# A change to a kernel

A Trainium2 kernel in Tile for eight cores. Each change is traced through the code before it is run; then its result is given, and at the end why.

## The inputs

From the reference program:

~~~python
D_MODEL = 1024
BATCH = 1
SEQ = 2048
DEPTH = 1
CTX_LEN = 256
GRID_W = 64
D_FOURIER = 512
N_FOURIER_GROUPS = 4
FOURIER_GROUP = D_FOURIER // N_FOURIER_GROUPS
D_RET = 512
N_RET_HEADS = 4
RET_HEAD_DIM = D_RET // N_RET_HEADS
D_MIX = D_FOURIER + D_RET
IN_SPLITS = (D_FOURIER, 2 * D_FOURIER, 2 * D_FOURIER + D_RET,
             2 * D_FOURIER + 2 * D_RET, 2 * D_FOURIER + 3 * D_RET)
D_IN = 2 * D_FOURIER + 4 * D_RET
RET_CHUNK = 128
ROPE_BASE = 10000.0
QK_SCALE = RET_HEAD_DIM ** -0.5
EPS = 1e-6
kernel_name = "hymba_fnet_retnet_prefix_dit_block"
_drawn_inputs = setup_float32
def setup_float32(seed: int = 0) -> dict:
    key = jax.random.key(0)
    ks = jax.random.split(key, 16)
    n = jax.random.normal
    base_gamma = 1.0 - 2.0 ** (-5.0 - np.arange(N_RET_HEADS, dtype=np.float32))
    base_logit = jnp.asarray(np.log(base_gamma / (1.0 - base_gamma)), jnp.float32)
    return {
        "x": n(ks[0], (BATCH, SEQ, D_MODEL), jnp.float32),
        "c": n(ks[1], (BATCH, D_MODEL), jnp.float32),
        "ctx": n(ks[2], (BATCH, CTX_LEN, D_MODEL), jnp.float32),
        "c_ctx": n(ks[3], (D_MODEL,), jnp.float32),
        "w_ada": n(ks[4], (DEPTH, D_MODEL, 3 * D_MODEL), jnp.float32) * (0.5 * D_MODEL ** -0.5),
        "b_ada": n(ks[5], (DEPTH, 3 * D_MODEL), jnp.float32) * 0.01,
        "g_pre": 1.0 + 0.02 * n(ks[6], (DEPTH, D_MODEL), jnp.float32),
        "g_post": 1.0 + 0.02 * n(ks[7], (DEPTH, D_MODEL), jnp.float32),
        "w_in": n(ks[8], (DEPTH, D_MODEL, D_IN), jnp.float32) * D_MODEL ** -0.5,
        "w_fourier": n(ks[9], (DEPTH, N_FOURIER_GROUPS, FOURIER_GROUP, FOURIER_GROUP), jnp.float32) * FOURIER_GROUP ** -0.5,
        "decay_logit": base_logit[None, None, :] + 0.05 * n(ks[10], (DEPTH, 2, N_RET_HEADS), jnp.float32),
        "ret_gn_gain": 1.0 + 0.02 * n(ks[11], (DEPTH, D_RET), jnp.float32),
        "w_out": n(ks[12], (DEPTH, D_MIX, D_MODEL), jnp.float32) * D_MIX ** -0.5,
    }
def setup_float32(seed=0):
    import zlib
    import numpy as np
    out = dict(_drawn_inputs(seed))
    spreads = {}
    factors = {'b_ada': 4.183, 'g_pre': 5.489, 'g_post': 8.0, 'ret_gn_gain': 8.0}
    for name, (base, spread) in spreads.items():
        noise = np.random.default_rng([zlib.crc32(name.encode()), seed]).standard_normal(out[name].shape)
        drawn = base * np.exp(spread * noise) if base else spread * noise
        out[name] = __import__('jax').numpy.asarray(drawn.astype(out[name].dtype))
    for name, factor in factors.items():
        out[name] = (out[name] * factor).astype(out[name].dtype)
    return out
def setup_inputs():
    return {k: jnp.asarray(v).astype(jnp.bfloat16) for k, v in setup_float32(0).items()}
~~~

## The kernel

This version passes the check below.

~~~python
import contextlib
import math
import numpy as np
import ml_dtypes
from concourse import mybir, bass
from concourse.libnrt import PhysicalAddress, get_dma_mask_from_physical, logical_to_physical_core_id
BF = mybir.dt.bfloat16
F32 = mybir.dt.float32
ACT = mybir.ActivationFunctionType
ALU = mybir.AluOpType
ENG = mybir.EngineType
GROUP = [list(range(8))]
EPS = 1e-6
DEPTH = 3
def input_shard_spec():
    ax = ("core_a", "core_b", "hbm")
    return {"w_ada": (None, None, ax), "b_ada": (None, ax)}
def _chunk(r):
    return r // 2 + 8 * (r % 2)
def _consts():
    bf = ml_dtypes.bfloat16
    p = np.arange(128)
    dft = np.zeros((8, 128, 4, 2, 129), np.float32)
    phase = np.zeros((8, 128, 2, 2, 66), np.float32)
    li = np.concatenate([np.arange(0, 129, 2), np.arange(1, 128, 2)])
    for r in range(8):
        n = 128 * np.arange(4)[None, :, None] + p[:, None, None]
        l = 128 * _chunk(r) + li
        ang = np.pi * (((2 * n + 1) * l[None, None, :]) % 4096) / 2048
        dft[r, :, :, 0, :] = np.cos(ang)
        dft[r, :, :, 1, :] = np.sin(ang)
        for a, part in enumerate((l[:65], l[65:])):
            phase[r, :, 0, a, :len(part)] = np.cos(np.pi * part / 2048)
            phase[r, :, 1, a, :len(part)] = np.sin(np.pi * part / 2048)
    inv = 10000.0 ** (-np.arange(32, dtype=np.float32) / 32)
    rot = np.zeros((8, 128, 2, 2, 128), np.float32)
    for r in range(8):
        for t in range(2):
            pos = 128 * (15 - _chunk(r) if t else _chunk(r)) + p
            ar = (pos // 64)[:, None] * inv[None, :]
            ac = (pos % 64)[:, None] * inv[None, :]
            rot[r, :, t, 0, :] = np.concatenate([np.cos(ar), np.cos(ar), np.cos(ac), np.cos(ac)], 1)
            rot[r, :, t, 1, :] = np.concatenate([-np.sin(ar), np.sin(ar), -np.sin(ac), np.sin(ac)], 1)
    a128 = 2 * np.pi * ((p[:, None] * p[None, :]) % 128) / 128
    cm = np.concatenate([np.eye(128), np.cos(a128) / 512, -np.sin(a128) / 512], 1)
    d = p[None, :] - p[:, None]
    cols = np.stack([127 - p, p, 255 - p, p, 127 - p, 128 + p], 1)
    cd = np.concatenate([np.maximum(d, 0), np.maximum(-d, 0),
                         np.broadcast_to(p + 1, (128, 128)), np.broadcast_to(128 - p, (128, 128))], 1)
    dp = np.concatenate([dft.reshape(8, 128, 1032), phase.reshape(8, 128, 264)], 2)
    return dp.astype(bf), rot.reshape(8, 128, 512).astype(bf), np.concatenate([cm, cols], 1).astype(bf), cd.astype(bf)
def kernel(tc, ins, outs):
    nc = tc.nc
    x, ctx = ins["x"][0], ins["ctx"][0]
    w_ada, b_ada = ins["w_ada"][0], ins["b_ada"][0]
    w_in, w_out = ins["w_in"][0], ins["w_out"][0]
    out = outs[0][0]
    dft_np, rot_np, cm_np, cd_np = _consts()
    cd_d = nc.inline_tensor(cd_np, name="cd_tab")
    dft_d = nc.inline_tensor(dft_np, name="dft_tab")
    rot_d = nc.inline_tensor(rot_np, name="rot_tab")
    cm_d = nc.inline_tensor(cm_np, name="cm_tab")
    with tc.sbuf_pool(name="sb", bufs=1) as sb, tc.sbuf_pool(name="wk", bufs=2) as wk, \
            tc.psum_pool(name="ps", bufs=1) as ps, \
            tc.manual_schedule(engines={ENG.PE, ENG.Activation, ENG.DVE, ENG.Pool, ENG.SP}):
        def pa(name, shape=(128, 512), dt=F32):
            return ps.tile(list(shape), dt, name=name, tag="a", bufs=6)
        def pt(name, shape, dt=BF):
            return ps.tile(list(shape), dt, name=name, tag="t", bufs=2)
        cs = sb.tile([128, 8, 2], BF, name="cs")
        cst = sb.tile([128, 2, 8], BF, name="cst")
        wa = sb.tile([128, 8, 384], BF, name="wa", tag="s1")
        cm = sb.tile([128, 262], BF, name="cm")
        cd = sb.tile([128, 512], BF, name="cd")
        vrow = sb.tile([32, 128], BF, name="vrow")
        dl = sb.tile([128, 2, 4], BF, name="dl")
        xt = sb.tile([128, 2, 1024], BF, name="xt")
        ct = sb.tile([128, 1, 1024], BF, name="ct", tag="ct")
        wpair = [sb.tile([128, 2, 8, 512], BF, name="w%d" % i, tag="w%d" % i) for i in range(3)]
        W_V, W_K, W_F, W_Q, W_FG, W_RG = (wpair[0][:, 0], wpair[0][:, 1], wpair[1][:, 0], wpair[1][:, 1],
                                          wpair[2][:, 0], wpair[2][:, 1])
        wo = sb.tile([128, 8, 1024], BF, name="wo")
        wc = sb.tile([128, 8, 256], BF, name="wc", tag="wcz")
        dftp = sb.tile([128, 1296], BF, name="dftp")
        dft = dftp[:, 0:1032].rearrange("p (a b c) -> p a b c", a=4, b=2)
        phase = dftp[:, 1032:1296].rearrange("p (s a l) -> p s a l", s=2, a=2)
        rot = sb.tile([128, 2, 2, 128], BF, name="rot")
        wf = sb.tile([128, 4, 128], BF, name="wf")
        eps = sb.tile([128, 1], F32, name="eps")
        lnsc = sb.tile([128, 1], F32, name="lnsc")
        warm = sb.tile([128, 1], F32, name="warm")
        adall = sb.tile([128, 8, 6], F32, name="adall")
        rb1 = sb.tile([128, 8, 2, 128], BF, name="rb1")
        rb2 = sb.tile([128, 8, 2, 128], BF, name="rb2")
        fe = sb.tile([128, 8, 4, 256], BF, name="fe")
        hTp = sb.tile([128, 8, 256], BF, name="hTp")
        cin = sb.tile([128, 2, 64], F32, name="cin")
        idt = sb.tile([128, 128], BF, name="idt")
        zz = sb.tile([128, 512], BF, name="zz", tag="zz")
        mhalf = sb.tile([128, 4], F32, name="mhalf")
        stack = contextlib.ExitStack()
        nc.gpsimd.memset(vrow[:], 0.0)
        nc.vector.memset(zz[:], 0.0)
        nc.vector.memset(eps[:], EPS)
        nc.vector.memset(mhalf[:], -0.5)
        nc.vector.memset(lnsc[:], -0.5 * math.log(128.0))
        apid = nc.scalar.partition_id()
        row0 = apid // 2 * 128 + (apid % 2) * 1024
        nc.scalar.dma_start(out=xt[:, 0, :], in_=x[bass.ds(row0, 128), :])
        nc.gpsimd.dma_start(out=vrow[20:23, :], in_=b_ada.rearrange("(a f) -> a f", f=128))
        nc.gpsimd.dma_start(out=vrow[0:8, :], in_=ins["g_pre"][0].rearrange("(a f) -> a f", f=128))
        nc.gpsimd.dma_start(out=vrow[8:16, :], in_=ins["g_post"][0].rearrange("(a f) -> a f", f=128))
        nc.gpsimd.dma_start(out=dl[:].rearrange("p a b -> p (a b)"), in_=ins["decay_logit"][0].rearrange("a b -> (a b)").partition_broadcast(128))
        nc.gpsimd.dma_start(out=vrow[24:28, :], in_=ins["ret_gn_gain"][0].rearrange("(a f) -> a f", f=128))
        sb1 = sb.tile([128, 8, 2, 128], BF, name="sb1", tag="sbx")
        nc.scalar.activation(warm[:], eps[:], ACT.Exp)
        ccx = stack.enter_context(tc.collective(replica_groups=GROUP, shared_outs=[adall[:], rb1[:], fe[:], rb2[:], hTp[:], cin[:]], sems=6))
        inflight = []
        def load(o, i, after=None):
            dma = nc.sync.dma_start(out=o, in_=i)
            deps = []
            if len(inflight) >= DEPTH + 6:
                deps.append(inflight[-DEPTH].ins.name)
            if after is not None:
                deps.append(after.ins.name)
            for d in deps:
                tc.add_manual_dep(dma.ins, d, mybir.DependencyInfo(mybir.DependencyClass.Sync, mybir.DependencyReason.DATA))
            inflight.append(dma)
        wav = w_ada.rearrange("(p j) n -> p j n", p=128)
        load(wa[:, 0:4], wav[:, 0:4])
        nc.sync.dma_start(out=cst[:, 0, :], in_=ins["c"][0].rearrange("(p j) -> p j", p=128))
        nc.sync.dma_start(out=cst[:, 1, :], in_=ins["c_ctx"].rearrange("(p j) -> p j", p=128))
        load(idt[:], cm_d[:, 0:128])
        load(wa[:, 4:8], wav[:, 4:8])
        pid = nc.sync.partition_id()
        nc.sync.dma_start(out=xt[:, 1, :], in_=x[bass.ds(1920 - (pid // 2 * 128 + (pid % 2) * 1024), 128), :])
        win = w_in.rearrange("(k p) n -> p k n", p=128)
        def load_w(o, col, after=None, halves=(0, 1)):
            for h in halves:
                load(o[:, 4 * h:4 * h + 4], win[:, 4 * h:4 * h + 4, col:col + 512], after if h == halves[0] else None)
        load(W_V[:, 0:2], win[:, 0:2, 2048:2560])
        load(W_V[:, 2:4], win[:, 2:4, 2048:2560])
        def loads_a(ada_done):
            load_w(W_V, 2048, ada_done, halves=(1,))
            load(cm[:], cm_d[:, 128:390])
            load_w(W_K, 1536)
            load(wf[:], ins["w_fourier"][0].rearrange("g c d -> c g d"))
            load(ct[:, 0, :], ctx[bass.ds((pid % 2) * 128, 128), :])
            nc.sync.dma_start(out=rot[:].rearrange("p a b c -> p (a b c)"), in_=rot_d[bass.ds(pid, 1)][0])
            nc.sync.dma_start(out=cd[:], in_=cd_d[:, :])
            load(W_F[:, :, 0:256], win[:, :, bass.ds((pid % 2) * 256, 256)])
            load_w(W_Q, 1024)
            load_w(W_FG, 512, halves=(0,))
        def loads_b(sb1_done, fsd_done, f_done):
            load(dftp[:], dft_d[bass.ds(pid, 1)][0], sb1_done)
            load_w(W_FG, 512, fsd_done, halves=(1,))
            load_w(W_RG, 2560, f_done, halves=(0,))
        def loads_c(scan_done):
            load_w(W_RG, 2560, scan_done, halves=(1,))
            wov = w_out.rearrange("(k p) n -> p k n", p=128)
            for h in range(4):
                load(wo[:, 2 * h:2 * h + 2], wov[:, 2 * h:2 * h + 2])
        def filler(n):
            fl = pa("fl")
            for _ in range(n):
                nc.tensor.matmul(fl[:], zz[:, 0:128], zz[:], start=True, stop=True)
        ident = idt[:]
        def row_stats(src, name):
            ss = sb.tile([128, 1], F32, name=name + "ss")
            j0 = wk.tile([128, 1024], BF, name="j0", tag="junk", bufs=1)
            for t in range(1):
                nc.scalar.activation(j0[:], src[:, t, :], ACT.Square, scale=1.0 / 32, accum_out=ss[:, t:t + 1])
            return ss
        def row_rstd(ss):
            nc.gpsimd.tensor_scalar(ss[:], ss[:], EPS, None, ALU.add)
            nc.gpsimd.tensor_tensor(ss[:], ss[:], mhalf[:, 0:1], ALU.pow)
        def normalize(src, ss, name):
            xn = sb.tile([128, 1, 1024], BF, name=name + "xn", tag="xn")
            nc.vector.tensor_scalar(xn[:, 0, :], src[:, 0, :], ss[:], None, ALU.mult)
            return xn
        def normalize_early(src, name):
            xn = sb.tile([128, 2, 1024], BF, name=name + "xn", tag="xn")
            j0 = wk.tile([128, 1024], BF, name="j0", tag="junk", bufs=1)
            j1 = wk.tile([128, 1024], BF, name="j1", tag="junk2", bufs=1)
            ss = [sb.tile([128, 3], F32, name=name + "ss%d" % t) for t in range(2)]
            def stats(t):
                nc.scalar.activation(j0[:, 0:512], src[:, t, 0:512], ACT.Square, scale=1.0 / 32, accum_out=ss[t][:, 0:1])
                nc.vector.scalar_tensor_tensor(j1[:, 0:512], src[:, t, 512:1024], 1.0 / 1024, src[:, t, 512:1024], ALU.mult, ALU.mult,
                                               accum_out=ss[t][:, 1:2])
            def rstd(t):
                nc.gpsimd.tensor_scalar(ss[t][:, 2:3], ss[t][:, 0:1], EPS, ss[t][:, 1:2], ALU.add, ALU.add)
                nc.gpsimd.tensor_tensor(ss[t][:, 2:3], ss[t][:, 2:3], mhalf[:, 0:1], ALU.pow)
            def scale(t):
                nc.vector.tensor_scalar(xn[:, t, :], src[:, t, :], ss[t][:, 2:3], None, ALU.mult)
            return xn, stats, rstd, scale
        def flip(xn, t, alloc):
            tps = [alloc("tp", (128, 4, 128), BF) for q in range(2)]
            for k in range(8):
                nc.tensor.transpose(tps[k % 2][:, k // 2, :], xn[:, t, 128 * k:128 * k + 128], ident)
            return tps
        def modulate(tps, which, dst, both, ks=range(8)):
            for k in ks:
                tp = tps[k % 2][:, k // 2, :]
                if k % 2 == 0 or not both:
                    nc.vector.tensor_scalar(dst[:, k], tp, smul[:, k, which:which + 1], sadd[:, k, which:which + 1],
                                            ALU.mult, ALU.add)
                else:
                    nc.scalar.activation(dst[:, k], tp, ACT.Identity, bias=sadd[:, k, which:which + 1],
                                         scale=smul[:, k, which:which + 1])
        abps = []
        def channel_tables():
            for i in range(2):
                abps.append(pa("abp"))
                nc.tensor.matmul(abps[i][:], cm[:, 128 * i:128 + 128 * i], wf[:].rearrange("p g d -> p (g d)"), start=True, stop=True)
        filler(8)
        lg = sb.tile([128, 2, 4], F32, name="lg")
        lt = sb.tile([128, 2, 4], F32, name="lt")
        kd = sb.tile([128, 2, 4], F32, name="kd")
        csf = sb.tile([128, 2, 8], F32, name="csf")
        nc.scalar.activation(csf[:], cst[:], ACT.Exp, scale=-1.0)
        nc.vector.tensor_scalar(csf[:], csf[:], 1.0, None, ALU.add)
        nc.vector.reciprocal(csf[:], csf[:])
        nc.vector.tensor_tensor(cs[:].rearrange("p j c -> p c j"), csf[:], cst[:], ALU.mult)
        vc = sb.tile([128, 32], F32, name="vc")
        xn, x_stats, x_rstd, x_scale = normalize_early(xt, "x")
        x_stats(0)
        x_rstd(0)
        ada_ps = pa("ada_ps", (128, 3, 2))
        for j in range(8):
            if j == 4:
                filler(3)
                vps = pa("vps", (128, 32), BF)
                nc.tensor.transpose(vps[:], vrow[:], ident[0:32, 0:32])
                nc.vector.tensor_copy(vc[:], vps[:])
            for b in range(3):
                am = nc.tensor.matmul(ada_ps[:, b, :], wa[:, j, 128 * b:128 * b + 128], cs[:, j, :], start=j == 0 and b == 0, stop=j == 7,
                                 skip_group_check=True)
        x_scale(0)
        ada = sb.tile([128, 3, 2], F32, name="ada")
        ada_done = nc.vector.tensor_tensor(ada[:], ada_ps[:], vc[:, 20:23].unsqueeze(2).to_broadcast([128, 3, 2]), ALU.add)
        loads_a(ada_done)
        x_stats(1)
        filler(2)
        tps0 = flip(xn, 0, pt)
        inc = ccx.remote_dma_broadcast_einops(adall[:], ada[:].rearrange("p a b -> p (a b)"), remote_sem=ccx.sems[0],
                                              repeat="R p f -> S p R f")
        x_rstd(1)
        ccx.wait_inc(ccx.sems[0], inc, acquire=[adall[:]])
        gpid = nc.gpsimd.partition_id()
        ghd = gpid // 2
        av = adall[:].rearrange("p r (b c) -> p (r b) c", c=2)
        smul = sb.tile([128, 8, 2], F32, name="smul")
        sadd = sb.tile([128, 8, 2], F32, name="sadd")
        nc.vector.scalar_tensor_tensor(smul[:], av[:, 8:16, :], 1.0, vc[:, 0:8].unsqueeze(2).to_broadcast([128, 8, 2]),
                                       ALU.add, ALU.mult)
        nc.vector.tensor_copy(sadd[:], av[:, 0:8, :])
        gcol = sb.tile([128, 8], BF, name="gcol")
        nc.vector.tensor_tensor(gcol[:], av[:, 16:24, 0], vc[:, 8:16], ALU.mult)
        gts = [pa("gt") for i in range(2)]
        for k in range(8):
            nc.tensor.matmul(gts[k // 4][:, 128 * (k % 4):128 * (k % 4) + 128], gcol[:, k:k + 1].to_broadcast([128, 128]), ident,
                             start=True, stop=True)
        hT = sb.tile([128, 8, 256], BF, name="hT")
        modulate(tps0, 0, hT[:, :, 0:128], True, range(4))
        x_scale(1)
        modulate(tps0, 0, hT[:, :, 0:128], True, range(4, 8))
        vps = [pa("vp") for t in range(2)]
        def project_v(t, ks):
            for k in ks:
                nc.tensor.matmul(vps[t][:], hT[:, k, 128 * t:128 * t + 128], W_V[:, k, :], start=k == 0, stop=k == 7)
        project_v(0, range(2))
        tps1 = flip(xn, 1, pa)
        modulate(tps1, 0, hT[:, :, 128:256], True)
        gtab = sb.tile([128, 1024], BF, name="gtab")
        for i in range(2):
            nc.scalar.copy(gtab[:, 512 * i:512 * i + 512], gts[i][:])
        nc.vector.tensor_scalar(lg[:], dl[:], 0.0, None, ALU.min)
        nc.vector.tensor_scalar(lt[:], dl[:], 0.0, None, ALU.max)
        nc.vector.tensor_tensor(lt[:], lg[:], lt[:], ALU.subtract)
        nc.scalar.activation(lt[:], lt[:], ACT.Exp)
        nc.scalar.activation(lt[:], lt[:], ACT.Ln, bias=1.0)
        nc.vector.tensor_tensor(lg[:], lg[:], lt[:], ALU.subtract)
        nc.vector.tensor_tensor(kd[:], lg[:], cm[:, 256:258].unsqueeze(2).to_broadcast([128, 2, 4]), ALU.mult)
        kdb = sb.tile([128, 2, 4], BF, name="kdb")
        nc.scalar.activation(kdb[:], kd[:], ACT.Exp)
        hTr = sb.tile([128, 8, 128], BF, name="hTr")
        nc.vector.tensor_copy(hTr[:], hT[:, :, 128:256][:, :, ::-1])
        own = sb.tile([128, 2], F32, name="own")
        nc.gpsimd.tensor_copy(own[:].unsqueeze(2), lg[:, :, bass.ds(ghd, 1)])
        kdc = sb.tile([128, 2], F32, name="kdc")
        nc.gpsimd.tensor_tensor(kdc[:], cm[:, bass.ds(258 + 2 * (gpid % 2), 2)], own[:], ALU.mult)
        def to_partner(dst, src, sem):
            ns = set()
            for arm in tc.SwitchCoreId([ENG.Pool]):
                r = arm.logical % 8
                peer = logical_to_physical_core_id(arm.logical - r + (r ^ 1), arm.node_id_4, trn_type="TRN2")
                pp = PhysicalAddress.from_phys(peer)
                mask = get_dma_mask_from_physical(arm.pa.phys, peer)
                ns.add((bin(mask).count("1"), bin(get_dma_mask_from_physical(peer, arm.pa.phys)).count("1")))
                ccx.remote_dma(dst, src(r), remote_sem=sem, pid=pp.pnc, routing_id=pp.rid, dma_engine_mask=mask)
            assert len(ns) == 1 and len(set(list(ns)[0])) == 1, ns
            return list(ns)[0][0]
        def project(w, t, name, src=None):
            pp = pa(name)
            for k in range(8):
                nc.tensor.matmul(pp[:], hTr[:, k, :] if src is hTr else hT[:, k, 128 * t:128 * t + 128], w[:, k, :], start=k == 0, stop=k == 7)
            return pp
        vb = sb.tile([128, 2, 512], BF, name="vb")
        vs = sb.tile([128, 2, 4, 2, 2, 64], BF, name="vs", tag="vs")
        project_v(0, range(2, 4))
        project_v(1, range(4))
        project_v(0, range(4, 8))
        project_v(1, range(4, 8))
        for t in range(2):
            nc.scalar.copy(vb[:, t, :], vps[t][:])
            for d in range(2):
                nc.vector.tensor_tensor(vs[:, t, :, :, d, :], vb[:, t, :].rearrange("p (h e c) -> p h e c", h=4, e=2),
                                        kdb[:, d, :].unsqueeze(2).unsqueeze(3).to_broadcast([128, 4, 2, 64]), ALU.mult)
        rots = {}
        def rotary(w, t, r, eng, early=False):
            qp = project(w, t, "qp")
            qb = wk.tile([128, 512], BF, name="qb", tag="qb")
            nc.scalar.copy(qb[:], qp[:])
            rots[t] = qb, r, eng
            if not early:
                rotary_rest(t)
        def rotary_rest(t, steps=(0, 1)):
            qb, r, eng = rots[t][:3]
            if 0 in steps:
                t1 = wk.tile([128, 512], BF, name="t1", tag="t1")
                t2 = wk.tile([128, 512], BF, name="t2", tag="t2")
                rots[t] += (t1, t2)
                eng.tensor_tensor(t1[:].rearrange("p (h d) -> p h d", h=4), qb[:].rearrange("p (h d) -> p h d", h=4),
                                  rot[:, t, 0, :].unsqueeze(1).to_broadcast([128, 4, 128]), ALU.mult)
                tv = t2[:].rearrange("p (h a s i) -> p h a s i", h=4, a=2, s=2)
                qv = qb[:].rearrange("p (h a s i) -> p h a s i", h=4, a=2, s=2)
                sv = rot[:, t, 1, :].rearrange("p (a s i) -> p a s i", a=2, s=2)
                for s in range(2):
                    eng.tensor_tensor(tv[:, :, :, s, :], qv[:, :, :, 1 - s, :],
                                      sv[:, :, s, :].unsqueeze(1).to_broadcast([128, 4, 2, 32]), ALU.mult)
            if 1 in steps:
                t1, t2 = rots[t][3:]
                eng.tensor_tensor(r[:, t, :], t1[:], t2[:], ALU.add)
        nc.gpsimd.tensor_copy(wc[:, :, 128:256], W_V[:, :, bass.ds(ghd * 128, 128)])
        nc.gpsimd.tensor_copy(wc[:, :, 0:128], W_K[:, :, bass.ds(ghd * 128, 128)])
        hinc = to_partner(hTp[:], lambda r: hT[:], ccx.sems[4])
        ccx.wait_inc(ccx.sems[4], hinc, acquire=[hTp[:]])
        kr = sb.tile([128, 2, 512], BF, name="kr", tag="kr")
        nc.scalar.activation(kdc[:], kdc[:], ACT.Exp)
        gam = sb.tile([128, 2], F32, name="gam")
        nc.scalar.activation(gam[:], own[:], ACT.Exp, scale=128.0)
        rotary(W_K, 0, kr, nc.vector)
        channel_tables()
        ab = sb.tile([128, 3, 4, 128], BF, name="ab")
        for i in range(2):
            nc.scalar.copy(ab[:, i].rearrange("p g d -> p (g d)"), abps[i][:])
        css = row_stats(ct, "c")
        row_rstd(css)
        cn = normalize(ct, css, "c")
        marg = sb.tile([128, 3, 4, 128], F32, name="marg", tag="s2")
        mtmp = sb.tile([128, 4, 128], F32, name="mtmp", tag="mt")
        def bh(col):
            return cd[:, col:col + 128].unsqueeze(1).to_broadcast([128, 4, 128])
        def lb(d):
            return lg[:, d, :].unsqueeze(2).to_broadcast([128, 4, 128])
        nc.gpsimd.tensor_tensor(marg[:, 0], bh(0), lb(0), ALU.mult)
        nc.gpsimd.tensor_tensor(mtmp[:], bh(128), lb(1), ALU.mult)
        nc.gpsimd.tensor_tensor(marg[:, 0], marg[:, 0], mtmp[:], ALU.add)
        nc.gpsimd.tensor_tensor(marg[:, 1], bh(256), lb(0), ALU.mult)
        nc.gpsimd.tensor_tensor(marg[:, 2], bh(384), lb(1), ALU.mult)
        nc.gpsimd.tensor_scalar(ab[:, 2], ab[:, 1], -1.0, None, ALU.mult)
        rotary(W_K, 1, kr, nc.vector)
        fo = wk.tile([128, 2, 256], F32, name="fo", tag="junk2", bufs=1)
        fsd = sb.tile([128, 2, 2, 256], F32, name="fsd", tag="xn")
        f = sb.tile([128, 4, 256], BF, name="f")
        def project_f(w):
            pp = pa("fp", (128, 256))
            for k in range(8):
                nc.tensor.matmul(pp[:], w[:, k, :], W_F[:, k, 0:256], start=k == 0, stop=k == 7)
            return pp
        fp = [project_f(w) for w in (hT[:, :, 0:128], hTr)]
        for i in range(2):
            nc.scalar.copy(fo[:, i], fp[i][:])
        hTpr = sb.tile([128, 8, 128], BF, name="hTpr", tag="ct")
        nc.vector.tensor_copy(hTpr[:], hTp[:, :, 128:256][:, :, ::-1])
        ctps = flip(cn, 0, pt)
        hcT = sb.tile([128, 8, 128], BF, name="hcT", tag="hk")
        modulate(ctps, 1, hcT, False)
        for t in range(2):
            for hp in range(2):
                sp = pa("sp", (128, 2, 256))
                for i in range(2):
                    h = 2 * hp + i
                    nc.tensor.matmul(sp[:, i, :], kr[:, t, 128 * h:128 * h + 128],
                                     vs[:, t, h].rearrange("p a b c -> p (a b c)"), start=True, stop=True)
                dst = sb1[:, 4 * hp:4 * hp + 4, t, :]
                srcv = sp[:].rearrange("p i (e c) -> p (i e) c", e=2)
                sb1_done = nc.scalar.copy(dst, srcv)
        inc = ccx.remote_dma_broadcast_einops(rb1[:].rearrange("p r a b -> p r (a b)"), sb1[:].rearrange("p r a b -> p r (a b)"),
                                              remote_sem=ccx.sems[1], rearrange="R p S f -> S p R f")
        fp = [project_f(hTp[:, :, 0:128])]
        cp = pa("cp", (128, 256))
        for k in range(8):
            nc.tensor.matmul(cp[:], hcT[:, k, :], wc[:, k, :], start=k == 0, stop=k == 7)
        kvc = sb.tile([128, 3, 128], BF, name="kvc")
        nc.scalar.copy(kvc[:, 0, :], cp[:, 0:128])
        nc.vector.tensor_tensor(kvc[:, 1:3, :], cp[:, 128:256].unsqueeze(1).to_broadcast([128, 2, 128]),
                                kdc[:].unsqueeze(2).to_broadcast([128, 2, 128]), ALU.mult)
        fp.append(project_f(hTpr))
        stp = pa("stp", (128, 2, 128))
        nc.tensor.matmul(stp[:].rearrange("p d e -> p (d e)"), kvc[:, 0, :], kvc[:, 1:3, :].rearrange("p d e -> p (d e)"),
                         start=True, stop=True)
        cst2 = sb.tile([128, 2, 2, 64], F32, name="cst2", tag="zz")
        nc.scalar.copy(cst2[:], stp[:].rearrange("p d (e c) -> p e d c", e=2))
        cinc = to_partner(cin[:], lambda r: cst2[:, 1 - r % 2], ccx.sems[5])
        cown = sb.tile([128, 2, 64], F32, name="cown")
        nc.scalar.copy(cown[:], stp[:, :, bass.ds((apid % 2) * 64, 64)])
        for i in range(2):
            fd = nc.vector.tensor_tensor(fsd[:, 1, i], fo[:, i], fp[i][:], ALU.subtract)
            if i == 0:
                fsd_done = fd
            nc.vector.tensor_tensor(fsd[:, 0, i], fo[:, i], fp[i][:], ALU.add)
        for i, a in ((1, 0), (0, 0), (0, 1), (1, 1)):
            f_done = (nc.gpsimd if (i, a) == (1, 0) else nc.vector).tensor_tensor(f[:, 2 * i + a], fsd[:, i, 0], fsd[:, i, 1],
                                                                                ALU.subtract if a else ALU.add)
        inc2 = ccx.remote_dma_broadcast_einops(fe[:].rearrange("p r a b -> p r (a b)"), f[:].rearrange("p a b -> p (a b)"),
                                               remote_sem=ccx.sems[2], repeat="R p f -> S p R f")
        loads_b(sb1_done, fsd_done, f_done)
        ccx.wait_inc(ccx.sems[5], cinc, acquire=[cin[:]])
        ccx.wait_inc(ccx.sems[1], inc, acquire=[rb1[:]])
        kT = sb.tile([128, 2, 4, 128], BF, name="kT", tag="hk")
        for t in range(2):
            kp = pt("kp", (128, 4, 128))
            for h in range(4):
                nc.tensor.transpose(kp[:, h, :], kr[:, t, 128 * h:128 * h + 128], ident)
            nc.scalar.copy(kT[:, t], kp[:])
        dec = sb.tile([128, 3, 4, 128], BF, name="dec")
        nc.scalar.activation(dec[:], marg[:], ACT.Exp, bias=lnsc[:])
        qr = sb.tile([128, 2, 512], BF, name="qr")
        rotary(W_Q, 0, qr, nc.gpsimd, early=True)
        rotary(W_Q, 1, qr, nc.gpsimd, early=True)
        sb2 = sb.tile([128, 16, 2, 64], BF, name="sb2", tag="sbx")
        so = sb.tile([128, 16, 2, 64], F32, name="so", tag="s2")
        r1 = rb1[:].rearrange("p r t (d e) -> p r t d e", d=2)
        slot = [(4 * c, 4 * (7 - c) + 3, 4 * (c - 8) + 2, 4 * (15 - c) + 1)[c // 4] for c in range(16)]
        assert (slot[0], slot[15]) == (0, 1)
        nc.vector.tensor_tensor(so[:, 0:2].rearrange("p s d e -> p (s d) e")[:, 0:4:3], cown[:], cin[:], ALU.add)
        rotary_rest(0)
        rotary_rest(1, (0,))
        def scan(cs):
            for c in cs:
                for d, a, b in ((0, slot[c], slot[c + 1]), (1, slot[15 - c], slot[14 - c])):
                    nc.vector.scalar_tensor_tensor(so[:, b, d, :], so[:, a, d, :], gam[:, d:d + 1], r1[:, a // 2, a % 2, d, :],
                                                   ALU.mult, ALU.add)
        def scan_out(late):
            for odd in range(2):
                sl = slice(1, 3) if odd != late else slice(0, 4, 3)
                sv, dv = [q[:].rearrange("p (T r t) d e -> p T r (t d) e", T=4, t=2)[:, :, odd, sl] for q in (so, sb2)]
                if late:
                    last = nc.vector.tensor_copy(dv, sv)
                else:
                    last = nc.scalar.copy(dv, sv)
            return last
        sg = sb.tile([128, 8, 256], BF, name="sg", tag="vs")
        def gate(half, w, ts):
            c0, c1 = 128 * ts[0], 128 * ts[-1] + 128
            for m in range(2):
                gp = pa("gp", (128, 2, c1 - c0))
                for i in range(2):
                    c = 128 * (2 * m + i)
                    for k in range(8):
                        nc.tensor.matmul(gp[:, i, :], w[:, k, c:c + 128], hT[:, k, c0:c1], start=k == 0, stop=k == 7)
                b = 4 * half + 2 * m
                nc.scalar.activation(sg[:, b:b + 2, c0:c1], gp[:], ACT.Silu)
        gps = []
        def gate_rg0(h):
            for m in range(2):
                if h == 0:
                    gps.append(pa("gp", (128, 2, 128)))
                for i in range(2):
                    c = 128 * (2 * m + i)
                    for k in range(4 * h, 4 * h + 4):
                        nc.tensor.matmul(gps[m][:, i, :], W_RG[:, k, c:c + 128], hT[:, k, 0:128], start=k == 0 and i == 0,
                                         stop=k == 7, skip_group_check=True)
                if h == 1:
                    nc.scalar.activation(sg[:, 4 + 2 * m:6 + 2 * m, 0:128], gps[m][:], ACT.Silu)
        qT = sb.tile([128, 2, 3, 4, 128], BF, name="qT")
        def flip_q(t):
            kp = pt("kp", (128, 4, 128))
            for h in range(4):
                nc.tensor.transpose(kp[:, h, :], qr[:, t, 128 * h:128 * h + 128], ident)
            nc.scalar.copy(qT[:, t, 0], kp[:])
        def decay_q(t):
            for d in range(2):
                (nc.vector, nc.gpsimd)[t].tensor_tensor(qT[:, t, 1 + d], qT[:, t, 0], dec[:, 1 + d], ALU.mult)
        scan(range(7))
        scan_out(0)
        gate(0, W_FG, (0, 1))
        scan(range(7, 15))
        scan_done = scan_out(1)
        flip_q(0)
        inc = ccx.remote_dma_broadcast_einops(rb2[:].rearrange("p r a b -> p r (a b)"),
                                              sb2[:].rearrange("p (r t) d e -> p r (t d e)", t=2),
                                              remote_sem=ccx.sems[3], rearrange="R p S f -> S p R f")
        loads_c(scan_done)
        rotary_rest(1, (1,))
        ccx.wait_inc(ccx.sems[2], inc2, acquire=[fe[:]])
        ccx.wait_inc(ccx.sems[3], inc, acquire=[rb2[:]])
        stack.close()
        sT = sb.tile([128, 2, 4, 128], BF, name="sT", tag="kr")
        def scores(t):
            scp = pa("scp", (128, 4, 128))
            for h in range(4):
                nc.tensor.matmul(scp[:, h, :], kT[:, t, h, :], qT[:, t, 0, h, :], start=True, stop=True)
            nc.vector.tensor_tensor(sT[:, t], scp[:], dec[:, 0], ALU.mult)
        zT = sb.tile([128, 8, 256], BF, name="zT", tag="wcz")
        eos, yps_f = {}, {}
        pc = sb.tile([128, 2, 4, 2, 66], BF, name="pc")
        pcr = sb.tile([128, 2, 4, 2, 66], BF, name="pcr")
        def fourier(par, gs=range(4)):
            n, l0 = (64, 65) if par else (65, 0)
            for g in gs:
                if par == 0:
                    eos[g] = pa("eo", (128, 2, 2, 65))
                for c in range(2):
                    for T in range(4):
                        nc.tensor.matmul(eos[g][:, par, c, 0:n], fe[:, 2 * T + g // 2, 2 * par + c, 128 * (g % 2):128 * (g % 2) + 128], dft[:, T, c, l0:l0 + n],
                                         start=T == 0, stop=T == 3)
        def fourier_evac(par):
            n = 64 if par else 65
            for g in range(4):
                nc.scalar.mul(pc[:, par, g, :, 0:n], eos[g][:, par, :, 0:n], -1.0 if par and g > 1 else 1.0)
        def fourier_turn(par, gs=slice(0, 4)):
            n = 64 if par else 65
            m = gs.stop - gs.start
            ts = []
            for i in range(2):
                tt = wk.tile([128, m, 2, 66], BF, name="tt%d" % i, tag="tt%d" % i)
                nc.vector.tensor_tensor(tt[:, :, :, 0:n], pc[:, par, gs, :, 0:n],
                                        phase[:, i, par, 0:n].unsqueeze(1).unsqueeze(1).to_broadcast([128, m, 2, n]), ALU.mult)
                ts.append(tt)
            nc.vector.tensor_tensor(pcr[:, par, gs, 0, 0:n], ts[0][:, :, 0, 0:n], ts[1][:, :, 1, 0:n], ALU.add)
            nc.vector.tensor_tensor(pcr[:, par, gs, 1, 0:n], ts[0][:, :, 1, 0:n], ts[1][:, :, 0, 0:n], ALU.subtract)
        def fourier_out(t):
            fourier_mm(t)
            fourier_gate(t)
        def fourier_mm(t):
            yps_f[t] = yp = pa("yp", (128, 4, 2, 64))
            for g in range(4):
                if t == 0:
                    for c in range(2):
                        nc.tensor.matmul(yp[:, g], ab[:, c, g, :], pcr[:, :, g, c, 0:64], start=c == 0, stop=c == 1)
                else:
                    for a in range(2):
                        for c in range(2):
                            nc.tensor.matmul(yp[:, g, a, :], ab[:, 2 * c, g, :], pcr[:, a, g, c, 1 - a:65 - a], start=c == 0, stop=c == 1)
        def fourier_gate(t):
            yp = yps_f[t]
            r = slice(128 * t, 128 * t + 128)
            nc.vector.tensor_tensor(zT[:, 0:4, r].rearrange("p g (l a) -> p g a l", a=2), yp[:] if t == 0 else yp[:, :, :, ::-1],
                                    sg[:, 0:4, r].rearrange("p g (l a) -> p g a l", a=2), ALU.mult)
        ons, lns = {}, {}
        def ret_out(t):
            op = pa("op", (128, 4, 128))
            for h in range(4):
                nc.tensor.matmul(op[:, h, :], sT[:, t, h, :], vb[:, t, 128 * h:128 * h + 128], start=True, stop=False)
                for d in range(2):
                    nc.tensor.matmul(op[:, h, :].rearrange("p (a b) -> p a b", a=2), qT[:, t, 1 + d, h, :],
                                     rb2[:, 2 * h:2 * h + 2, t, 64 * d:64 * d + 64], start=False, stop=d == 1)
            ons[t] = op
        def ret_ln(t):
            ret_stats(t)
            ret_scale(t)
        def ret_stats(t):
            op = ons[t]
            st = wk.tile([128, 4, 6], F32, name="st", tag="st")
            mv = wk.tile([128, 4, 2], F32, name="mv", tag="mv")
            for h in range(4):
                nc.vector.bn_stats(st[:, h, :], op[:, h, :])
            for h in range(4):
                nc.vector.bn_aggr(mv[:, h, :], st[:, h, :])
            lns[t] = op, mv
        def ret_scale(t):
            op, mv = lns[t]
            rs = wk.tile([128, 4], F32, name="rs", tag="rs")
            if t == 0:
                nc.gpsimd.tensor_scalar(rs[:], mv[:, :, 1], EPS, None, ALU.add)
                nc.gpsimd.tensor_tensor(rs[:], rs[:], mhalf[:], ALU.pow)
            else:
                nc.scalar.activation(rs[:], mv[:, :, 1], ACT.Sqrt, bias=eps[:])
                nc.vector.reciprocal(rs[:], rs[:])
            on = wk.tile([128, 4, 128], BF, name="on", tag="on")
            nb = wk.tile([128, 4], F32, name="nb", tag="nb")
            nc.vector.scalar_tensor_tensor(nb[:], mv[:, :, 0], -1.0, rs[:], ALU.mult, ALU.mult)
            for h in range(4):
                nc.scalar.activation(on[:, h, :], op[:, h, :], ACT.Identity, bias=nb[:, h:h + 1], scale=rs[:, h:h + 1])
            ons[t] = on
        def ret_flip(t):
            otp = pt("otp", (128, 4, 128))
            for h in range(4):
                nc.tensor.transpose(otp[:, h, :], ons[t][:, h, :], ident)
            r = slice(128 * t, 128 * t + 128)
            for h in range(4):
                nc.vector.scalar_tensor_tensor(zT[:, 4 + h, r], otp[:, h, :], vc[:, 24 + h:25 + h], sg[:, 4 + h, r], ALU.mult, ALU.mult)
        decay_q(0)
        fourier(0)
        fourier_evac(0)
        scores(0)
        fourier(1)
        fourier_evac(1)
        flip_q(1)
        decay_q(1)
        fourier_turn(0)
        fourier_turn(1)
        gate_rg0(0)
        ret_out(0)
        ret_stats(0)
        scores(1)
        fourier_out(0)
        gate_rg0(1)
        ret_scale(0)
        ret_out(1)
        ret_stats(1)
        fourier_mm(1)
        o = sb.tile([128, 2, 1024], BF, name="o", tag="s1")
        oe = [sb.tile([128, 8, 1024], BF, name="oe%d" % i, tag=("w1", "oe1")[i]) for i in range(2)]
        ostack = contextlib.ExitStack()
        occ = ostack.enter_context(tc.collective(replica_groups=GROUP, shared_outs=[q[:] for q in oe], sems=28,
                                                 alternate_barrier_sems=True))
        for t in range(2):
            ms = wk.tile([128, 6], F32, name="ms", tag="ms")
            junk = wk.tile([128, 1024], BF, name="junk", tag="junk", bufs=1)
            yt = sb.tile([128, 512], F32, name="yt", tag="s2")
            yn = wk.tile([128, 512], BF, name="yn", tag="t1")
            pieces = ((0, 512), (512, 320), (832, 192))
            banks = [pa("yps") for _ in pieces]
            def part(i, ks):
                for k in ks:
                    nc.tensor.matmul(banks[i][:, 0:pieces[i][1]], zT[:, k, 128 * t:128 * t + 128],
                                     wo[:, k, pieces[i][0]:pieces[i][0] + pieces[i][1]], start=k == 0, stop=k == 7)
            for i in range(3):
                part(i, range(4))
                if t == 0 and i == 0:
                    nc.scalar.activation(warm[:], eps[:], ACT.Sqrt)
                    ret_flip(0)
                    ret_scale(1)
                    fourier_gate(1)
            for i, (c0, n) in enumerate(pieces):
                yps = banks[i]
                if t == 0 and i == 0:
                    for j in range(3):
                        part(j, (4, 5))
                part(i, (6, 7) if t == 0 else range(4, 8))
                nc.scalar.activation(junk[:, c0:c0 + n], yps[:, 0:n], ACT.Square, scale=1.0 / 32, accum_out=ms[:, i:i + 1])
                if i == 0:
                    nc.vector.tensor_tensor(yt[:, 0:512], yps[:], gtab[:, 0:512], ALU.mult)
                elif i == 1:
                    nc.vector.scalar_tensor_tensor(ms[:, 3:4], ms[:, 0:1], EPS, ms[:, 1:2], ALU.add, ALU.add)
                else:
                    nc.scalar.activation(ms[:, 4:5], ms[:, 2:3], ACT.Sqrt, bias=ms[:, 3:4])
            nc.vector.reciprocal(ms[:, 5:6], ms[:, 4:5])
            for i, (c0, n) in list(enumerate(pieces))[1:]:
                nc.scalar.mul(yn[:, c0 - 512:c0 - 512 + n], banks[i][:, 0:n], ms[:, 5:6])
            nc.vector.scalar_tensor_tensor(o[:, t, 0:512], yt[:, 0:512], ms[:, 5:6], xt[:, t, 0:512], ALU.mult, ALU.add)
            nc.vector.tensor_tensor(yn[:], yn[:], gtab[:, 512:1024], ALU.mult)
            nc.vector.tensor_tensor(o[:, t, 512:1024], yn[:], xt[:, t, 512:1024], ALU.add)
            if t == 0:
                gate(1, W_RG, (1,))
                nc.scalar.activation(warm[:], eps[:], ACT.Sqrt)
                ret_flip(1)
            for arm in tc.SwitchCoreId([ENG.Pool, ENG.SP]):
                r = arm.logical % 8
                def core(q):
                    return logical_to_physical_core_id(arm.logical - r + q, arm.node_id_4, trn_type="TRN2")
                def store(q, u, e, src, eng=nc.sync):
                    row = 128 * (15 - _chunk(q) if u else _chunk(q))
                    eng.dma_start(out=out[row:row + 128, 512 * e:512 * e + 512], in_=src[:, 512 * e:512 * e + 512])
                pa0 = PhysicalAddress.from_phys(core(0))
                if r > 0:
                    for e in range(2):
                        c = slice(512 * e, 512 * e + 512)
                        occ.remote_dma(oe[t][:, r, c], o[:, t, c], remote_sem=occ.sems[14 * t + 7 * e + r - 1], pid=pa0.pnc,
                                       routing_id=pa0.rid, dma_engine_mask=get_dma_mask_from_physical(arm.pa.phys, core(0)))
                elif t == 0:
                    occ.wait_entry_barrier(synchronizes=[q[:] for q in oe])
                    for e in range(2):
                        store(0, 0, e, o[:, 0, :])
                else:
                    for u in range(2):
                        if u == 1:
                            for e in range(2):
                                store(0, 1, e, o[:, 1, :])
                        for e in range(2):
                            for q in (4, 6, 5, 7, 2, 1, 3):
                                n = bin(get_dma_mask_from_physical(core(q), core(0))).count("1")
                                occ.wait_inc(occ.sems[14 * u + 7 * e + q - 1], n, acquire=[oe[u][:, q, 512 * e:512 * e + 512]])
                                store(q, u, e, oe[u][:, q, :], nc.gpsimd if q < 4 else nc.sync)
        ostack.close()
~~~

## The check

Each version is built for the chip and then run in the instruction-level simulator with its race detector on. The run must end, and the outputs must be finite and agree with the reference within bounds. A version can fail by a data race, a semaphore race, a deadlock, NaN or inf, wrong values, a read of memory that it has not written, or a refusal by the build. The simulator fills memory that was never written with NaN and refuses most reads of bytes that still belong to an earlier tile. Tile gives a tile its slot at its first write; tiles of one tag take their slots in the order in which the code first writes them, while other ready work may be reordered; a deadlock over slots is found when the kernel is built.

## Change 1, to the kernel above

~~~diff
--- before.py
+++ after.py
@@ -107,10 +107,10 @@
         apid = nc.scalar.partition_id()
         row0 = apid // 2 * 128 + (apid % 2) * 1024
         nc.scalar.dma_start(out=xt[:, 0, :], in_=x[bass.ds(row0, 128), :])
+        nc.gpsimd.dma_start(out=dl[:].rearrange("p a b -> p (a b)"), in_=ins["decay_logit"][0].rearrange("a b -> (a b)").partition_broadcast(128))
         nc.gpsimd.dma_start(out=vrow[20:23, :], in_=b_ada.rearrange("(a f) -> a f", f=128))
         nc.gpsimd.dma_start(out=vrow[0:8, :], in_=ins["g_pre"][0].rearrange("(a f) -> a f", f=128))
         nc.gpsimd.dma_start(out=vrow[8:16, :], in_=ins["g_post"][0].rearrange("(a f) -> a f", f=128))
-        nc.gpsimd.dma_start(out=dl[:].rearrange("p a b -> p (a b)"), in_=ins["decay_logit"][0].rearrange("a b -> (a b)").partition_broadcast(128))
         nc.gpsimd.dma_start(out=vrow[24:28, :], in_=ins["ret_gn_gain"][0].rearrange("(a f) -> a f", f=128))
         sb1 = sb.tile([128, 8, 2, 128], BF, name="sb1", tag="sbx")
         nc.scalar.activation(warm[:], eps[:], ACT.Exp)
@@ -138,13 +138,13 @@
         def load_w(o, col, after=None, halves=(0, 1)):
             for h in halves:
                 load(o[:, 4 * h:4 * h + 4], win[:, 4 * h:4 * h + 4, col:col + 512], after if h == halves[0] else None)
+        load(cm[:], cm_d[:, 128:390])
+        load(wf[:], ins["w_fourier"][0].rearrange("g c d -> c g d"))
         load(W_V[:, 0:2], win[:, 0:2, 2048:2560])
-        load(W_V[:, 2:4], win[:, 2:4, 2048:2560])
         def loads_a(ada_done):
-            load_w(W_V, 2048, ada_done, halves=(1,))
-            load(cm[:], cm_d[:, 128:390])
+            load(W_V[:, 2:4], win[:, 2:4, 2048:2560], ada_done)
+            load_w(W_V, 2048, halves=(1,))
             load_w(W_K, 1536)
-            load(wf[:], ins["w_fourier"][0].rearrange("g c d -> c g d"))
             load(ct[:, 0, :], ctx[bass.ds((pid % 2) * 128, 128), :])
             nc.sync.dma_start(out=rot[:].rearrange("p a b c -> p (a b c)"), in_=rot_d[bass.ds(pid, 1)][0])
             nc.sync.dma_start(out=cd[:], in_=cd_d[:, :])
@@ -160,8 +160,8 @@
             wov = w_out.rearrange("(k p) n -> p k n", p=128)
             for h in range(4):
                 load(wo[:, 2 * h:2 * h + 2], wov[:, 2 * h:2 * h + 2])
+        fl = pa("fl")
         def filler(n):
-            fl = pa("fl")
             for _ in range(n):
                 nc.tensor.matmul(fl[:], zz[:, 0:128], zz[:], start=True, stop=True)
         ident = idt[:]
@@ -223,8 +223,15 @@
         nc.vector.tensor_tensor(cs[:].rearrange("p j c -> p c j"), csf[:], cst[:], ALU.mult)
         vc = sb.tile([128, 32], F32, name="vc")
         xn, x_stats, x_rstd, x_scale = normalize_early(xt, "x")
+        nc.vector.tensor_scalar(lg[:], dl[:], 0.0, None, ALU.min)
+        nc.vector.tensor_scalar(lt[:], dl[:], 0.0, None, ALU.max)
+        nc.vector.tensor_tensor(lt[:], lg[:], lt[:], ALU.subtract)
+        nc.scalar.activation(lt[:], lt[:], ACT.Exp)
+        nc.scalar.activation(lt[:], lt[:], ACT.Ln, bias=1.0)
         x_stats(0)
         x_rstd(0)
+        nc.vector.tensor_tensor(lg[:], lg[:], lt[:], ALU.subtract)
+        nc.scalar.activation(warm[:], eps[:], ACT.Exp)
         ada_ps = pa("ada_ps", (128, 3, 2))
         for j in range(8):
             if j == 4:
@@ -242,6 +249,7 @@
         x_stats(1)
         filler(2)
         tps0 = flip(xn, 0, pt)
+        channel_tables()
         inc = ccx.remote_dma_broadcast_einops(adall[:], ada[:].rearrange("p a b -> p (a b)"), remote_sem=ccx.sems[0],
                                               repeat="R p f -> S p R f")
         x_rstd(1)
@@ -261,25 +269,23 @@
             nc.tensor.matmul(gts[k // 4][:, 128 * (k % 4):128 * (k % 4) + 128], gcol[:, k:k + 1].to_broadcast([128, 128]), ident,
                              start=True, stop=True)
         hT = sb.tile([128, 8, 256], BF, name="hT")
+        ab = sb.tile([128, 3, 4, 128], BF, name="ab")
+        nc.scalar.copy(ab[:, 0].rearrange("p g d -> p (g d)"), abps[0][:])
         modulate(tps0, 0, hT[:, :, 0:128], True, range(4))
         x_scale(1)
         modulate(tps0, 0, hT[:, :, 0:128], True, range(4, 8))
-        vps = [pa("vp") for t in range(2)]
+        vps = [pa("vp")]
         def project_v(t, ks):
             for k in ks:
                 nc.tensor.matmul(vps[t][:], hT[:, k, 128 * t:128 * t + 128], W_V[:, k, :], start=k == 0, stop=k == 7)
         project_v(0, range(2))
+        nc.scalar.copy(ab[:, 1].rearrange("p g d -> p (g d)"), abps[1][:])
         tps1 = flip(xn, 1, pa)
+        vps.append(pa("vp"))
         modulate(tps1, 0, hT[:, :, 128:256], True)
         gtab = sb.tile([128, 1024], BF, name="gtab")
         for i in range(2):
             nc.scalar.copy(gtab[:, 512 * i:512 * i + 512], gts[i][:])
-        nc.vector.tensor_scalar(lg[:], dl[:], 0.0, None, ALU.min)
-        nc.vector.tensor_scalar(lt[:], dl[:], 0.0, None, ALU.max)
-        nc.vector.tensor_tensor(lt[:], lg[:], lt[:], ALU.subtract)
-        nc.scalar.activation(lt[:], lt[:], ACT.Exp)
-        nc.scalar.activation(lt[:], lt[:], ACT.Ln, bias=1.0)
-        nc.vector.tensor_tensor(lg[:], lg[:], lt[:], ALU.subtract)
         nc.vector.tensor_tensor(kd[:], lg[:], cm[:, 256:258].unsqueeze(2).to_broadcast([128, 2, 4]), ALU.mult)
         kdb = sb.tile([128, 2, 4], BF, name="kdb")
         nc.scalar.activation(kdb[:], kd[:], ACT.Exp)
@@ -350,10 +356,6 @@
         gam = sb.tile([128, 2], F32, name="gam")
         nc.scalar.activation(gam[:], own[:], ACT.Exp, scale=128.0)
         rotary(W_K, 0, kr, nc.vector)
-        channel_tables()
-        ab = sb.tile([128, 3, 4, 128], BF, name="ab")
-        for i in range(2):
-            nc.scalar.copy(ab[:, i].rearrange("p g d -> p (g d)"), abps[i][:])
         css = row_stats(ct, "c")
         row_rstd(css)
         cn = normalize(ct, css, "c")
~~~

### Trace

1. Hunks in order.
 - The Pool-queue load of `dl` moves ahead of the three `vrow` loads.
 - On the SP queue, the loads of `cm` and `wf` move ahead of `W_V[:, 0:2]`. `W_V[:, 2:4]` moves into `loads_a` and takes the `ada_done` dependency, which `load_w(W_V, 2048, halves=(1,))` loses.
 - `fl = pa("fl")` is made once instead of once per `filler` call (PSUM tag "a", 6 slots).
 - The chain on `lg`/`lt` moves up to around `x_stats(0)`, and a `warm` Exp is added.
 - `channel_tables()` moves to just after `flip(xn, 0, pt)` (two "a" tiles).
 - The two `ab` copies move and split around `modulate`. The second `vp` tile is created later, by `vps.append`.
 - The old `lg`/`lt` block and the old table block are removed.

2. `dl` load. Its destination is its own tile, and the `vrow` memset still precedes the `vrow` DMAs in the code. The new first reader is `nc.vector.tensor_scalar(lg[:], dl[:], 0.0, None, ALU.min)`, which follows the DMA in the code, so the tracked read-after-write dependency makes DVE wait for it. The Trainium skill's DMA page warns that a queue's order does not order completion. No two of these DMAs depend on each other's bytes, so the swap costs nothing.

3. SP loads, counted through `inflight`. Indices now: 0 `wa[:,0:4]`, 1 `idt`, 2 `wa[:,4:8]`, 3 `cm`, 4 `wf`, 5 `W_V[:,0:2]`. In `loads_a`: 6 `W_V[:,2:4]`, 7 `W_V[:,4:8]`, 8 and 9 the two halves of `W_K`, 10 `ct`.
 The throttle `len(inflight) >= DEPTH + 6` first acts at length 9, on the second half of `W_K`, whose dependency is `inflight[-3]`, index 6. That is an earlier load on the same issuing queue. Before the change index 9 was `wf` and its target was `cm`. The total up to `ct` is ten loads in both versions, so later targets are unaffected.
 Are any bytes of `W_V` now unloaded? The pieces 0:2, 2:4 and 4:8 cover all eight k blocks.

4. Can the `ada_done` wait on load 6 close a cycle? SP stops there, and the remaining `loads_a` transfers follow it. `ada_done` reads `ada_ps` and `vc`. `ada_ps` needs `wa` and `cs`, so it needs `cst`. `vc` needs `vrow` through a transpose with `idt`. All of these are issued on SP before load 6, or on Pool. Load 6 is absent from that chain, so there is no cycle. The new early consumers of `cm` and `wf` use loads 3 and 4, also ahead of load 6.

5. `lg`/`lt`. Allocation is at `lg = sb.tile(...)`, after `filler(8)` and before the new lines. DVE writes min into `lg` and max into `lt`, then `lt = lg - lt`. ACT runs Exp and then Ln with bias 1.0 on `lt`. After `x_rstd(0)`, DVE runs `lg = lg - lt`.
 With z the logit, that is min(z,0) − ln(1+exp(−|z|)), the log-sigmoid, as before. Does DVE's `x_stats(0)` between the halves interfere? It writes `j1` and `ss` only.
 Does an ACT/DVE loop appear? ACT Exp waits for DVE's first three operations. DVE's last subtract waits for ACT's Ln, which precedes `x_stats(0)`'s Square in the ACT stream. The waits run forward in the code.
 Readers of `lg` (`kd`, `own`, `marg`) all come later, and no other line writes `lg` in between. The same-engine read-after-write hazard that the skill's Vector engine page warns of is covered by tracked dependencies, since these are ordinary tile accesses outside any critical section.

6. The new `warm` Exp reads `eps`, set by the DVE memset, and writes a tile that nothing reads. The Ln/Exp table change costs time only: the Trainium skill's ScalarE page says a back-end pass inserts a load before every activation that needs one.

7. `fl`. The PE writes it in `filler(8)`, `filler(3)` and `filler(2)`, each matmul with `start=True, stop=True` into `[128,512]` fp32, exactly 2 KiB and one bank. Nothing reads it. It now stays live from the first call to the third. No `filler` call follows `filler(2)`, so the release comes there. `zz`, its operand, is handed to `cst2` by tag much later. The open `ada_ps` group sits in another bank, so `fl`'s accumulation flags cannot clear its bits.

8. Tag "a" tiles by first write: `fl`, `ada_ps`, `vps`, `abp`, `abp`, `gt`, `gt`, `vp[0]`, `tp`, `tp`, `vp[1]`, first `qp`. For each reuse, is the previous owner finished by an earlier line?
 - `fl` ended at `filler(2)`, earlier in the PE stream.
 - `ada_ps` is read last by the `ada_done` add, before `vp[0]`.
 - `vps` is read by `tensor_copy(vc[:], vps[:])`.
 - The first `abp` is read by `nc.scalar.copy(ab[:, 0]...)`, before `flip(xn, 1, pa)`.
 - The second `abp` is read by the `ab[:, 1]` copy, and `vp[1]` is first written by `project_v(1, range(4))`.
 - Both `gt` are read by the `gtab` copies, before `rotary(W_K, 0, ...)`.
 The tightest point is flip 1. Live there are `gt` twice, `vp[0]`, `tp` twice, and `abp[1]` if its copy is still pending: six of six. This fits without waiting on any later line.

9. Does the tight point make a cross-engine cycle? PE at `flip(xn, 1, pa)` waits for ACT's `ab[:, 0]` copy and for DVE's `x_scale(1)`. The ACT copy waits only on `channel_tables`, earlier on PE. `x_scale(1)` follows `modulate` on k = 0..3, whose inputs `tps0`, `smul` and `sadd` come from earlier PE, DVE and collective work.
 ACT's `ab[:, 1]` copy sits behind its odd-k `modulate` pieces, which need the same inputs and nothing from flip 1. PE's `project_v(1, ...)` later needs that copy, again behind. No backward wait is found. The two "t" slots still hold only `tps0` here.

10. `channel_tables` operands. `cm[:, 128*i:128+128*i]` is 0:128 for i = 0 but 128:256 for i = 1, inside the 262 columns. `wf` is flattened to 512 columns, so each output fills one bank. `abps` is defined before the call. The PE reaches it after `flip(xn, 0)` and before the `gt` matmuls, and waits for loads 3 and 4.

11. `vps` naming. In the `j == 4` branch it names the transpose tile, then `vps = [pa("vp")]` rebinds it. `project_v` looks the name up at call time. `project_v(0, range(2))` uses entry 0. `vps.append(pa("vp"))` precedes `project_v(1, range(4))`. The evacuation loop `for t in range(2)` finds both entries.

12. `ab` is created once, with the same shape, before both copies. Its readers are Pool's `ab[:, 2]` scaling and the `fourier_mm` matmuls, both later. `ab[:, 0]` and `ab[:, 1]` are fully written by 512-element ACT copies from PSUM, a legal path. The removed later block had no waits attached, and later "a" tiles simply meet two fewer predecessors. The `remote_dma` buffers and `ccx` semaphores are not touched; `channel_tables` stands before the first broadcast without sharing bytes with it.

13. Weighing: values are the same formulas, every moved read has its producer earlier, and no shape grows. The riskiest new access is the second `tp` of flip 1 and then `vp[1]` taking the `abp` slots. It is closed by `nc.scalar.copy(ab[:, 1].rearrange(...), abps[1][:])`, which stands before `flip(xn, 1, pa)`, with the `ab[:, 0]` copy earlier still. The forecast is that the version passes.

Verdict before the run: it passes the check (chance of passing: 94 in 100).

### Result

The version passed the check.

## Why change 1 passed

A near version deadlocked:

~~~text
concourse.bass_interp.DeadlockException: Deadlock detected!
Tile tp_299 (needed by I-301, InstMatmult from kernel.py::199) is waiting for a slot of tag 'a' of pool 'ps' (bufs=6); all of that tag's slots are held by abp_258, abp_260, gt_274, gt_275, tp_298, vp_294.
If the tiles on a line above must be live at the same time, raise bufs= for their tag or give some of them another tag.
Core 0, ins I-302, InstMatmult from kernel.py::199 deadlocked waiting for instruction I-301, InstMatmult from kernel.py::199 to start in instruction I-302
Core 0, ins I-303, InstMatmult from kernel.py::199 deadlocked waiting for instruction I-302, InstMatmult from kernel.py::199 to start in instruction I-303
[cut]
~~~

From that version to this one:

~~~diff
--- before.py
+++ after.py
@@ -161,6 +161,6 @@
             for h in range(4):
                 load(wo[:, 2 * h:2 * h + 2], wov[:, 2 * h:2 * h + 2])
+        fl = pa("fl")
         def filler(n):
-            fl = pa("fl")
             for _ in range(n):
                 nc.tensor.matmul(fl[:], zz[:, 0:128], zz[:], start=True, stop=True)
@@ -270,20 +270,21 @@
                              start=True, stop=True)
         hT = sb.tile([128, 8, 256], BF, name="hT")
+        ab = sb.tile([128, 3, 4, 128], BF, name="ab")
+        nc.scalar.copy(ab[:, 0].rearrange("p g d -> p (g d)"), abps[0][:])
         modulate(tps0, 0, hT[:, :, 0:128], True, range(4))
         x_scale(1)
         modulate(tps0, 0, hT[:, :, 0:128], True, range(4, 8))
-        vps = [pa("vp") for t in range(2)]
+        vps = [pa("vp")]
         def project_v(t, ks):
             for k in ks:
                 nc.tensor.matmul(vps[t][:], hT[:, k, 128 * t:128 * t + 128], W_V[:, k, :], start=k == 0, stop=k == 7)
         project_v(0, range(2))
+        nc.scalar.copy(ab[:, 1].rearrange("p g d -> p (g d)"), abps[1][:])
         tps1 = flip(xn, 1, pa)
+        vps.append(pa("vp"))
         modulate(tps1, 0, hT[:, :, 128:256], True)
         gtab = sb.tile([128, 1024], BF, name="gtab")
         for i in range(2):
             nc.scalar.copy(gtab[:, 512 * i:512 * i + 512], gts[i][:])
-        ab = sb.tile([128, 3, 4, 128], BF, name="ab")
-        for i in range(2):
-            nc.scalar.copy(ab[:, i].rearrange("p g d -> p (g d)"), abps[i][:])
         nc.vector.tensor_tensor(kd[:], lg[:], cm[:, 256:258].unsqueeze(2).to_broadcast([128, 2, 4]), ALU.mult)
         kdb = sb.tile([128, 2, 4], BF, name="kdb")
~~~

The tight place is `tps1 = flip(xn, 1, pa)`, which needs two more slots of tag "a" (`bufs=6`). At that point `gt` holds two slots and `vp` one, so the two `tp` tiles fit only if the `abp` pair gives up at least one slot in time. `nc.scalar.copy(ab[:, 0]..., abps[0][:])` stands before the first `modulate`, and `nc.scalar.copy(ab[:, 1]..., abps[1][:])` before the flip. Both read only what `channel_tables()` wrote earlier on PE, and nothing ahead of them on ACT needs this flip.

The near version copied both tables after the `gtab` copies. Its message lists the holders as `abp_258, abp_260, gt_274, gt_275, tp_298, vp_294`, with `tp_299` waiting. All six were taken. On ACT the `abp` and `gt` readers stood behind `modulate(tps1, ...)`, whose odd k take `tps[k % 2]`, the very `tp_299` that had no slot. That is the cycle.

The rule comes from the message and the code: under `manual_schedule`, when every slot of a tag is held, at least one holder's last access must neither sit on an engine behind an instruction that needs the tile waiting for its slot nor wait for work that does. The single `fl` and the later `vps.append` differ too. The message shows one `vp` and no `fl` among the holders, so the early copies are what break this cycle. Whether the other two edits are needed alone is not run.

On a chip. No chip run of this version is shown, and a pass in the simulator leaves that open.

The trace in hindsight. Steps 8 and 9 decided it: they counted six of six at flip 1 and showed the `ab` copies ahead of it. Two details are false. Step 3 concludes "so later targets are unaffected", but the throttle targets of `ct`, `W_F` and the first half of `W_Q` (indices 7, 8 and 9) were the two halves of `W_K` and `wf`, and are now `W_V[:, 4:8]` and the two halves of `W_K`; all are earlier loads on the same queue, so no cycle follows. Step 4 says the transfers before load 6 carry the chain and "the remaining `loads_a` transfers follow it", which holds. Step 9's "needs that copy" order holds as well, but step 12 says "later "a" tiles simply meet two fewer predecessors": the two `abp` tiles are moved earlier, not removed, so only the tiles between the old and new places change order. Step 10 says "128:256 for i = 1"; the slice `128 * i:128 + 128 * i` gives that, so it stands. The result settles the slot doubt and the order of loads.

To carry over. When tiles of a PSUM tag are created earlier, list who holds each slot at the tightest allocation and check that enough holders to make room have a last access that neither is queued behind an instruction that needs the waiting tile nor waits for work that is.
